# A change to a kernel

A Trainium2 kernel in raw Bass for eight cores. Each change is traced through the code before it is run; then its result is given, and at the end why.

## The inputs

From the reference program:

~~~python
D_MODEL = 1024
BATCH = 8
SEQ = 2048
DEPTH = 1
D_MIX = D_MODEL
D_REC = D_MIX // 2
D_ATT = D_MIX - D_REC
N_LRU_BLOCKS = 8
LRU_BLOCK = D_REC // N_LRU_BLOCKS
LRU_C = 8.0
CONV_WIDTH = 4
HEAD_DIM = 64
N_HEADS = D_ATT // HEAD_DIM
DILATED_PATTERNS = ((128, 1), (512, 4), (2048, 16))
ROPE_THETA = 10000.0
NORM_EPS = 1e-6
NEG_INF = -1e30
D_IN_PROJ = 2 * D_REC + 4 * D_ATT
SPLIT_IDX = (D_REC, 2 * D_REC, 2 * D_REC + D_ATT, 2 * D_REC + 2 * D_ATT, 2 * D_REC + 3 * D_ATT)
def setup_inputs(seed: int = 0) -> dict:
    key = jax.random.key(seed)
    ks = jax.random.split(key, 20)
    D = D_MODEL
    nrm = lambda k, shape, fan_in: jax.random.normal(k, shape, jnp.float32) * fan_in ** -0.5
    x = jax.random.normal(ks[0], (BATCH, SEQ, D), jnp.float32)
    c = jax.random.normal(ks[1], (BATCH, D), jnp.float32)
    offsets = jax.random.randint(ks[2], (BATCH, 1), 0, 4096, dtype=jnp.int32)
    positions = offsets + jnp.arange(SEQ, dtype=jnp.int32)[None, :]
    w_ada = nrm(ks[3], (DEPTH, D, 3 * D), D) * 0.5
    b_ada = 0.02 * jax.random.normal(ks[4], (DEPTH, 3 * D), jnp.float32)
    norm_pre = 1.0 + 0.1 * jax.random.normal(ks[5], (DEPTH, D), jnp.float32)
    norm_post = 1.0 + 0.1 * jax.random.normal(ks[6], (DEPTH, D), jnp.float32)
    w_in = nrm(ks[7], (DEPTH, D, D_IN_PROJ), D)
    conv_w = nrm(ks[8], (DEPTH, CONV_WIDTH, D_REC), CONV_WIDTH)
    conv_b = 0.02 * jax.random.normal(ks[9], (DEPTH, D_REC), jnp.float32)
    w_rg_a = nrm(ks[10], (DEPTH, N_LRU_BLOCKS, LRU_BLOCK, LRU_BLOCK), LRU_BLOCK)
    b_rg_a = 0.02 * jax.random.normal(ks[11], (DEPTH, D_REC), jnp.float32)
    w_rg_x = nrm(ks[12], (DEPTH, N_LRU_BLOCKS, LRU_BLOCK, LRU_BLOCK), LRU_BLOCK)
    b_rg_x = 0.02 * jax.random.normal(ks[13], (DEPTH, D_REC), jnp.float32)
    a_c = jax.random.uniform(ks[14], (DEPTH, D_REC), jnp.float32, 0.9, 0.999)
    a_base = a_c ** (1.0 / LRU_C)
    lru_lambda = jnp.log(a_base) - jnp.log1p(-a_base)
    norm_rec = 1.0 + 0.1 * jax.random.normal(ks[15], (DEPTH, D_REC), jnp.float32)
    norm_att = 1.0 + 0.1 * jax.random.normal(ks[16], (DEPTH, D_ATT), jnp.float32)
    w_out = nrm(ks[17], (DEPTH, D_MIX, D), D_MIX)
    return {'x': x, 'c': c, 'positions': positions, 'w_ada': w_ada, 'b_ada': b_ada,
            'norm_pre': norm_pre, 'norm_post': norm_post, 'w_in': w_in, 'conv_w': conv_w,
            'conv_b': conv_b, 'w_rg_a': w_rg_a, 'b_rg_a': b_rg_a, 'w_rg_x': w_rg_x,
            'b_rg_x': b_rg_x, 'lru_lambda': lru_lambda, 'norm_rec': norm_rec,
            'norm_att': norm_att, 'w_out': w_out}
~~~

## The kernel

This version passes the check below. Parts that the changes do not touch are left out, as marked.

~~~python
import contextlib
import numpy as np
import concourse.bass as bass
import concourse.mybir as mybir
from concourse.ap import AP
from concourse.bass_utils import run_bass_kernel_spmd
F32 = mybir.dt.float32
BF16 = mybir.dt.bfloat16
I32 = mybir.dt.int32
ALU = mybir.AluOpType
AF = mybir.ActivationFunctionType
D = 1024
S = 2048
NB = 16
EPS = 1e-6
PI = float(np.pi)
def view(ap, dims, off=0):
    return AP(ap.tensor, ap.offset + off, [list(ap.ap[0])] + [list(d) for d in dims])
class Sems:
    def __init__(self, nc, st):
        self.nc, self.st, self.made = nc, st, {}
    def __call__(self, name):
        if name not in self.made:
            self.made[name] = self.st.enter_context(self.nc.semaphore(name))
        return self.made[name]
PP_C, PP_NPRE, PP_CONVW, PP_CONVB, PP_BA, PP_BX, PP_LAM, PP_NREC, PP_NATT, PP_INVF, PP_BSH, PP_BSC = 0, 8, 16, 32, 36, 40, 44, 48, 52, 56, 88, 96
NPP = 104
SM_SC, SM_G1, SM_SHIFT, SM_C4, SM_N4, SM_N8, SM_SS, SM_STD, SM_RSTD = 0, 8, 16, 24, 28, 32, 36, 52, 68
SM_CARRY, SM_ONE, SM_SSP, SM_STDP, SM_RSTDP, SM_POSF, SM_SP, SM_HB, SM_LNH = 84, 88, 96, 112, 128, 144, 160, 164, 172
FILL = [[("q", 2 * s), ("v", 2 * s), ("q", 2 * s + 1), ("v", 2 * s + 1)] for s in range(8)]
# ... lines 31 to 34 left out
NS = 16
QK = [f for slot in FILL for f in slot if f[0] in "qk"]
QKI = {f: i for i, f in enumerate(QK)}
XN_SLOT = {0: 1, 2: 2, 4: 3}
XT_SLOT = {1: 1, 3: 2, 5: 3}
GN_SLOT = 11
PROJ = [(s, p) for s in range(NS) for p in range(2 + len(FILL[s]))]
PROJI = {sp: n for n, sp in enumerate(PROJ)}
def build_program():
    nc = bass.Bass("TRN2", target_bir_lowering=False)
    x_d = nc.dram_tensor("x", [S, D], F32, kind="ExternalInput").ap()
    pp_d = nc.dram_tensor("pp", [128, NPP], F32, kind="ExternalInput").ap()
    pos_d = nc.dram_tensor("pos", [128, NB], I32, kind="ExternalInput").ap()
    wada_d = nc.dram_tensor("w_ada", [D, 3 * D], F32, kind="ExternalInput").ap()
    rows_d = nc.dram_tensor("rows", [1, 4 * D], F32, kind="ExternalInput").ap()
    wlru_d = nc.dram_tensor("w_lru", [8 * 128, D], F32, kind="ExternalInput").ap()
    watt_d = nc.dram_tensor("w_att", [4 * 128, 4 * D], F32, kind="ExternalInput").ap()
    wout_d = nc.dram_tensor("w_out", [D, D], F32, kind="ExternalInput").ap()
    wbd_d = nc.dram_tensor("wbd", [128, 8 * 128], F32, kind="ExternalInput").ap()
    mask_d = nc.dram_tensor("maskT", [128, 256], F32, kind="ExternalInput").ap()
    vscr_d = nc.dram_tensor("vscr", [S, 512], BF16, kind="Internal").ap()
    out_d = nc.dram_tensor("out", [S, D], F32, kind="ExternalOutput").ap()
    NW = 53000
    with contextlib.ExitStack() as st:
        big = st.enter_context(nc.sbuf_tensor("big", [128, NW], F32))
        ps = st.enter_context(nc.psum_tensor("ps", [128, 4096], F32))
        sem = Sems(nc, st)
        def bank(b, lo=0, hi=512, p0=0, p1=128):
            return ps[p0:p1, b * 512 + lo:b * 512 + hi]
        def bank16(b, p0=0, p1=128):
            return ps[p0:p1, b * 512:(b + 1) * 512].bitcast(BF16)
        cur = [0]
        def alloc(nwords):
            o = cur[0]
            cur[0] += nwords
            assert cur[0] <= NW, cur[0]
            return o
        def f32v(off, n, p0=0, p1=128):
            return big[p0:p1, off:off + n]
        def b16v(off, n, p0=0, p1=128):
            return big[p0:p1, off:off + n // 2].bitcast(BF16)
# ... lines 76 to 87 left out
        maskT = b16v(o_mask, 256)
# ... lines 89 to 91 left out
        ones32 = f32v(o_ones32, 128)
# ... lines 93 to 95 left out
        def smc(c0, n=1):
            return sm[:, c0:c0 + n]
        def ppc(c0, n=1):
            return pp[:, c0:c0 + n]
        o_hT = alloc(8 * S // 2)
# ... lines 101 to 109 left out
        WX = [b16v(o_WX + g * 2048, 8 * 512).rearrange("p (c k n) -> p c k n", c=4, k=8) for g in range(2)]
        WA = [b16v(o_WA + g * 2048, 8 * 512).rearrange("p (k n) -> p k n", k=8) for g in range(2)]
        W_OF = {"v": WA[0], "q": WA[1], "k": WA[0], "g": WA[1]}
        cosF = f32v(o_cs, NB * 32)
        sinS = f32v(o_cs + NB * 32, NB * 64)
        XA = [f32v(o_LT + cj * 516, 516) for cj in range(4)]
# ... lines 116 to 118 left out
        SGA = [b16v(o_t + 1024 + i * 256, 512) for i in range(3)]
        SQ = [b16v(o_t + 1792 + i * 256, 512) for i in range(4)]
        RBC = f32v(o_t + 2816, 512)
        QR = [b16v(o_t + 3328 + i * 256, 512) for i in range(2)]
        A2 = [f32v(o_t + 3840 + i * 512, 512) for i in range(2)]
        o_R = o_yT + 4096
        XC, II, RR, AA = [[f32v(o_R + (2 * g + i) * 512, 512) for i in range(2)] for g in range(4)]
        QT = b16v(o_QT, 4 * S).rearrange("p (j t) -> p j t", j=4)
        KT = b16v(o_KT, 4 * S).rearrange("p (j t) -> p j t", j=4)
# ... lines 128 to 130 left out
        wada_sl = [f32v(o, 2048) for o in o_wada]
        acc = f32v(o_R, 2048)
# ... lines 133 to 139 left out
        mask32 = f32v(o_mask32, 256)
        posi = big[:, o_ang + 2048:o_ang + 2048 + NB].bitcast(I32)
        ANG = f32v(o_ang, 512)
        KI = big[:, o_ang + 512:o_ang + 1024].bitcast(I32)
        KF = f32v(o_ang + 1024, 512)
        SN = f32v(o_ang + 1536, 512)
# ... lines 146 to 160 left out
        LD = [f32v(o_LD + s * 512, 512) for s in range(2)]
        TN = f32v(o_TN, 512)
        YB4 = [f32v(o_YB + s * 512, 512) for s in range(4)]
        SQ4 = [b16v(o_SQ + s * 256, 512) for s in range(4)]
        RB = f32v(o_RB, 512)
        TRI_LE = maskT[:, 0:128]
        TRI_GE = maskT[:, 128:256]
# ... lines 168 to 172 left out
        def before(s):
            return [QKI[f] for f in FILL[s - 1][2:] if f[0] in "qk"] if s >= 1 else []
        def here(s):
            return [QKI[f] for f in FILL[s][:2] if f[0] in "qk"] if s < NS else []
        def pbank(s, p):
            return bank(2 + PROJI[s, p] % 4)
        def gate_bank(s, g):
            return g if s < NS - 1 else 6 + g
        def projection_read(n):
            s, p = PROJ[n]
            if p < 2:
                return ("a_xa", s + 1) if p == 0 else ("a_ga", s + 1)
            kind, i = FILL[s][p - 2]
            if kind == "v":
                return "a_v", i + 1
            if kind == "g":
                return "a_gb", i + 1
            return "v_rot", 2 * QKI[kind, i] + 2
        TR = [("x", 0, 0), ("x", 0, 1)]
# ... lines 192 to 198 left out
        TRI = {u: i for i, u in enumerate(TR)}
        TRI["x", 0, 2], TRI["x", 0, 3] = -6, -5
        def tr_bank(u):
            return 6 + TRI[u] % 2 if TRI[u] >= 0 else 6 + TRI[u]
        def transpose_read(u):
            if u[0] == "x":
                return [("v_hT" if u[2] % 2 else "a_hT", 4 * u[1] + 2 * (u[2] // 2) + 2)]
            if u[0] == "gn":
                return [("v_gnb", u[1] + 1)]
            return [("a_qk", u[1] + 1)]
        items = [(c, j, k) for c in range(4) for j in range(4) for k in range(5) if not (c == 0 and k == 3)]
        NI = len(items)
# ... lines 211 to 245 left out
            else:
                for r in range(16):
                    mm.append((bank(bN, r, 512, r0, r1)[:, ::16], V3[:, r, h, :], Pt[pt][:, a, 32 * r:32 * r + 32], "N"))
                    mm.append((bank(bD, r, 512, r0, r1)[:, ::16], ones64, Pt[pt][:, a, 32 * r:32 * r + 32], "D"))
            return mm
        block = st.enter_context(nc.Block())
        @block.sync
        def _(sp):
            sp.dma_start(out=pp, in_=pp_d).then_inc(sem("ld_pp"), 16)
            def ld_ada(kc):
                sp.dma_start(out=wada_sl[kc], in_=wada_d[kc * 128:(kc + 1) * 128, 0:2 * D]).then_inc(sem("ld_wada%d" % kc), 16)
            def ld_x(blk):
                if blk >= 4:
                    sp.wait_ge(sem("v_xn"), blk - 3)
                sp.dma_start(out=xs[blk % 4], in_=x_d[blk * 128:(blk + 1) * 128, :]).then_inc(sem("ld_x%d" % (blk % 4)), 16)
            ld_ada(0)
            sp.dma_start(out=posi, in_=pos_d).then_inc(sem("ld_pos"), 16)
            ld_x(0)
            sp.dma_start(out=mask32, in_=mask_d).then_inc(sem("ld_mask"), 16)
            for t in range(1, 4):
                ld_ada(t)
                ld_x(t)
            for t in range(4, 8):
                ld_ada(t)
            sp.dma_start(out=wbd.rearrange("p g m -> p (g m)"), in_=wbd_d).then_inc(sem("ld_wbd"), 16)
            for t in range(4, NB):
                ld_x(t)
            sp.wait_ge(sem("v_xn"), NB)
            for kc in range(8):
                if kc >= 2:
                    sp.wait_ge(sem("v_accg"), kc - 1)
                sp.dma_start(out=wg_sl[kc % 2], in_=wada_d[kc * 128:(kc + 1) * 128, 2 * D:3 * D]).then_inc(sem("ld_wg%d" % (kc % 2)), 16)
            for i in range(2):
                sp.wait_ge(sem("v_accg"), 7 + i)
                sp.dma_start(out=wg_sl[i], in_=AP(rows_d.tensor, (2 + i) * D, [[0, 128], [1, D]])).then_inc(sem("ld_wg%d" % i), 16)
            sp.wait_ge(sem("a_v"), NB)
            sp.dma_start(out=vscr_d.rearrange("(b p) e -> p b e", p=128), in_=V1.rearrange("p b h m -> p b (h m)")).then_inc(sem("st_vscr"), 16)
            sp.wait_ge(sem("st_vscr"), 16)
            sp.wait_ge(sem("t_ga"), NS)
            sp.dma_start(out=V2.rearrange("p (n r) h m -> p n (r h m)", n=4),
                         in_=vscr_d.rearrange("(n i r) e -> i n (r e)", n=4, r=4)).then_inc(sem("ld_v2"), 16)
            sp.wait_ge(sem("t_gb"), 16)
            sp.dma_start(out=V3.rearrange("p b h m -> p b (h m)").rearrange("p b e -> p (b e)"),
                         in_=vscr_d.rearrange("(i r) e -> i (r e)", r=16)).then_inc(sem("ld_v3"), 16)
            sp.wait_ge(sem("t_s"), NI)
            for t in range(NB + 2):
                if t < NB:
                    if t >= 4:
                        sp.wait_ge(sem("p_add"), t - 3)
                    sp.dma_start(out=xs5[t % 4], in_=x_d[t * 128:(t + 1) * 128, :]).then_inc(sem("ld_xr%d" % (t % 4)), 16)
                blk = t - 2
                if blk >= 0:
                    sp.wait_ge(sem("p_add"), blk + 1)
                    sp.dma_start(out=out_d[blk * 128:(blk + 1) * 128, :], in_=T5[blk % 4]).then_inc(sem("st_out%d" % (blk % 4)), 16)
            for s in range(4):
                sp.wait_ge(sem("st_out%d" % s), 16 * (NB // 4))
        @block.gpsimd
        def _(pool):
            def load_x(g, cj):
                r0 = (g * 4 + cj) * 128
                pool.dma_start(out=WX[g][:, cj].rearrange("p k n -> p (k n)"), in_=wlru_d[r0:r0 + 128, :]).then_inc(sem("ld_p%s%d" % ("xg"[g], cj)), 16)
            def load_w(kind):
                r0 = "vqkg".index(kind) * 128
                pool.dma_start(out=W_OF[kind].rearrange("p k n -> p (k n)"), in_=watt_d[r0:r0 + 128, :]).then_inc(sem("ld_w" + kind), 16)
            c = sem("p_const")
            pool.memset(sm, 0.0).then_inc(c, 1)
            pool.wait_ge(c, 1)
            pool.memset(smc(SM_LNH), float(np.log(0.5))).then_inc(c, 1)
            pool.memset(ones32, 1.0).then_inc(c, 1)
            pool.memset(ident32, 0.0).then_inc(c, 1)
            pool.wait_ge(c, 4)
            pool.affine_select(out=ident32, in_=ident32, pattern=[[-1, 128]], compare_op=ALU.not_equal, fill=1.0,
                               base=0, channel_multiplier=1).then_inc(c, 1)
            pool.memset(onesb, 1.0).then_inc(c, 1)
            pool.memset(ones64, 1.0).then_inc(c, 1)
            pool.wait_ge(sem("ld_wada4"), 16)
            load_x(0, 0)
            load_x(1, 0)
            pool.wait_ge(sem("ld_wada6"), 16)
            load_w("v")
            load_w("q")
            for cj in range(1, 4):
                load_x(0, cj)
                load_x(1, cj)
            pool.wait_ge(sem("v_acc"), 8)
            for cj in range(4):
                pool.memset(XA[cj][:, 0:4], 0.0).then_inc(sem("p_xa0"), 1)
            def tail(s):
                X = XA[s % 4]
                pool.wait_ge(sem("v_conv"), 4 * s + 4)
                pool.tensor_copy(out=X[:, 1:4], in_=X[:, 513:516]).then_inc(sem("p_tail"), 1)
            for s in range(NS):
                if s == 7:
                    pool.wait_ge(sem("t_v"), NB)
# ... lines 340 to 358 left out
            for blk in range(NB):
                s = blk % 4
                pool.wait_ge(sem("v_t5"), blk + 1)
                pool.wait_ge(sem("ld_xr%d" % s), 16 * (blk // 4 + 1))
                pool.tensor_tensor(out=T5[s], in0=T5[s], in1=xs5[s], op=ALU.add).then_inc(sem("p_add"), 1)
        @block.tensor
        def _(pe):
            def turn(n):
                if n >= 4:
                    name, v = projection_read(n - 4)
                    pe.wait_ge(sem(name), v)
                return bank(2 + n % 4)
            def tr_turn(u):
                if TRI[u] >= 2:
                    for name, v in transpose_read(TR[TRI[u] - 2]):
                        pe.wait_ge(sem(name), v)
                return tr_bank(u)
            def x_transpose(tc, p):
                pe.wait_ge(sem("v_xn"), 4 * tc + 4)
                pb = bank16(tr_turn(("x", tc, p)))
                for b in range(4):
                    for kk in range(2):
                        ins = pe.transpose(out=pb[:, kk * 512 + b * 128:kk * 512 + (b + 1) * 128],
                                           in_=xn[b][:, (2 * p + kk) * 128:(2 * p + kk + 1) * 128], identity=ident)
                ins.then_inc(sem("t_xT"), 1)
            def ada_columns():
                pe.wait_ge(sem("v_acc"), 8)
                pe.wait_ge(sem("p_const"), 3)
                for i in range(16):
                    ins = pe.matmul(bank(5, i, i + 1), lhsT=acc[:, i * 128:(i + 1) * 128], rhs=ones32[:, 0:1], start=True, stop=True)
                ins.then_inc(sem("t_modc"), 1)
            def modulated(tc):
                pe.wait_ge(sem("a_hT"), 4 * tc + 4)
                pe.wait_ge(sem("v_hT"), 4 * tc + 4)
            def in_proj(g, s):
                tc, cj = s // 4, s % 4
                if s < 4:
                    pe.wait_ge(sem("ld_p%s%d" % ("xg"[g], cj)), 16)
                if cj == 0:
                    modulated(tc)
                o = turn(PROJI[s, g])
                for kc in range(8):
                    ins = pe.matmul(o, lhsT=WX[g][:, cj, kc, :], rhs=hT[:, kc, tc * 512:(tc + 1) * 512], start=(kc == 0), stop=(kc == 7))
                ins.then_inc(sem("t_ga" if g else "t_xa"), 1)
            def fill(s, p):
                kind, i = FILL[s][p]
                W_ = W_OF[kind]
                if i == 0:
                    pe.wait_ge(sem("ld_w" + kind), 16)
                if kind in "vq":
                    modulated(i // 4)
                o = turn(PROJI[s, 2 + p])
                if kind == "g":
                    cj, tc = i // 4, i % 4
                    for kc in range(8):
                        ins = pe.matmul(o, lhsT=W_[:, kc, cj * 128:(cj + 1) * 128], rhs=hT[:, kc, tc * 512:(tc + 1) * 512],
                                        start=(kc == 0), stop=(kc == 7))
                    ins.then_inc(sem("t_gb"), 1)
                else:
                    for kc in range(8):
                        ins = pe.matmul(o, lhsT=hT[:, kc, i * 128:(i + 1) * 128], rhs=W_[:, kc, :], start=(kc == 0), stop=(kc == 7))
                    ins.then_inc(sem("t_v" if kind == "v" else "t_qk"), 1)
            def qk_transpose(i):
                pe.wait_ge(sem("v_qr"), i + 1)
                pb = bank16(tr_turn(("qk", i)))
                for j in range(4):
                    ins = pe.transpose(out=pb[:, j * 128:(j + 1) * 128], in_=QR[i % 2][:, j * 128:(j + 1) * 128], identity=ident)
                ins.then_inc(sem("t_qT"), 1)
            def gates(s):
                cj = s % 4
                pe.wait_ge(sem("v_conv"), 4 * s + 4)
                for g in range(2):
                    if s == NS - 1:
                        pe.wait_ge(sem("a_qk"), len(QK))
                    elif s >= 1:
                        pe.wait_ge(sem("a_ri"), 2 * (s - 1) + g + 1)
                    if g == 0 and s >= 6 and (s - 6) % 4 == 0:
                        pe.wait_ge(sem("a_rbc"), 2 * ((s - 6) // 4) + 1)
                    pe.matmul(bank(gate_bank(s, g)), lhsT=wbd[:, g * 4 + cj, :], rhs=XC[s % 2], start=True, stop=True).then_inc(sem("t_gate"), 1)
            def lru_ss(tc, b):
                pe.wait_ge(sem("a_sq"), 4 * tc + 4)
                pe.wait_ge(sem("a_ri"), 2 * (4 * tc + 5) + 1 if b == 0 else 2 * NS)
                for cj in range(4):
                    ins = pe.matmul(bank(b), lhsT=onesb, rhs=SQ[cj], start=(cj == 0), stop=(cj == 3))
                ins.then_inc(sem("t_ss"), 1)
            def gate_sum(h):
                pe.wait_ge(sem("v_accg"), 8)
                pe.matmul(bank(tr_turn(("gn", h))), lhsT=ones32, rhs=gn_bc[:, h * 512:(h + 1) * 512], start=True, stop=True).then_inc(sem("t_gn"), 1)
            pe.wait_ge(sem("v_const"), 1)
            for p in range(4):
                x_transpose(0, p)
            ada_columns()
            pe.wait_ge(sem("ld_wbd"), 16)
            for s in range(NS):
                if s >= 1:
                    gates(s - 1)
                if s < NS:
                    in_proj(0, s)
                    in_proj(1, s)
                    for p in range(2):
                        if s in XT_SLOT:
# ... lines 460 to 476 left out
            def scores(i):
# ... lines 478 to 486 left out
                for idx in range(len(sp[0])):
                    for a in range(2):
                        (lh, rh, lo, hi) = sp[a][idx]
                        ins = pe.matmul(bank(sb_ + a, lo, hi), lhsT=lh, rhs=rh, start=True, stop=True)
                ins.then_inc(sem("t_s"), 1)
            def values(i):
                c, j, kind = items[i]
# ... lines 494 to 512 left out
                for idx in range(len(mms[0])):
                    for a in range(2):
                        (of, lh, rh, what) = mms[a][idx]
                        ins = pe.matmul(of, lhsT=lh, rhs=rh, start=fresh[what, a], stop=False, skip_group_check=True)
                        fresh[what, a] = False
                ins.then_inc(sem("t_pv"), 1)
            def att_ss(i):
                c, j, kind = items[i]
                if kind != 4 or j != 3:
                    return
                pe.wait_ge(sem("p_sqs"), 4 * c + 4)
                for jj in range(4):
                    ins = pe.matmul(bank(7), lhsT=onesb, rhs=SQ4[jj], start=(jj == 0), stop=(jj == 3))
                ins.then_inc(sem("t_ssb"), 1)
            pe.wait_ge(sem("a_qk"), len(QK))
            pe.wait_ge(sem("v_gnb"), 2)
# ... lines 529 to 541 left out
            for blk in range(NB):
# ... lines 543 to 545 left out
                for h in range(2):
                    for ec in range(8):
                        ins = pe.matmul(bank(b0 + h), lhsT=yT[:, ec, blk * 128:(blk + 1) * 128], rhs=woutb[:, ec, h * 512:(h + 1) * 512],
                                        start=(ec == 0), stop=(ec == 7))
                ins.then_inc(sem("t_out"), 1)
        @block.scalar
        def _(act):
            act.wait_ge(sem("ld_pp"), 16)
            act.wait_ge(sem("p_const"), 2)
            act.activation(out=smc(SM_SC, 8), in_=ppc(PP_C, 8), func=AF.Silu).then_inc(sem("a_sc"), 1)
            act.activation(out=smc(SM_SP, 4), in_=ppc(PP_LAM, 4), func=AF.Exp, scale=-1.0).then_inc(sem("a_sp"), 1)
            act.wait_ge(sem("a_sp"), 1)
            act.activation(out=smc(SM_SP, 4), in_=smc(SM_SP, 4), func=AF.Ln, bias=1.0).then_inc(sem("a_sp"), 1)
            def x_square(tc, bs):
                if tc >= 1:
                    act.wait_ge(sem("t_xT"), 4 * tc)
                for b in bs:
                    act.wait_ge(sem("ld_x%d" % b), 16 * (tc + 1))
                    act.activation(out=xn[b], in_=xs[b], func=AF.Square, accum_out=smc(SM_SS + 4 * tc + b)).then_inc(sem("a_ss"), 1)
            def x_rstd(tc):
                act.wait_ge(sem("a_ss"), 4 * tc + 4)
                act.activation(out=smc(SM_STD + 4 * tc, 4), in_=smc(SM_SS + 4 * tc, 4), func=AF.Ln, scale=1.0 / D, bias=EPS).then_inc(sem("a_std"), 1)
                act.wait_ge(sem("a_std"), tc + 1)
                act.activation(out=smc(SM_RSTD + 4 * tc, 4), in_=smc(SM_STD + 4 * tc, 4), func=AF.Exp, scale=-0.5).then_inc(sem("a_rstd"), 1)
            def hT_even(tc, ps_):
                for p in ps_:
                    act.wait_ge(sem("t_xT"), 4 * tc + p + 1)
                    for kk in range(2):
                        kc = 2 * p + kk
                        act.activation(out=hT[:, kc, tc * 512:(tc + 1) * 512], in_=bank16(tr_bank(("x", tc, p)))[:, kk * 512:(kk + 1) * 512],
                                       func=AF.Identity, scale=smc(SM_G1 + kc), bias=smc(SM_SHIFT + kc)).then_inc(sem("a_hT"), 1)
            x_square(0, range(4))
            x_rstd(0)
            act.wait_ge(sem("v_ang"), 9)
            act.activation(out=SN, in_=ANG, func=AF.Sin).then_inc(sem("a_sin"), 1)
            act.wait_ge(sem("v_g1"), 3)
            hT_even(0, (0, 2))
            act.wait_ge(sem("v_ang"), 14)
            act.wait_ge(sem("v_trig"), 2)
            act.activation(out=SN, in_=ANG, func=AF.Sin).then_inc(sem("a_sin"), 1)
            def evac_xa(s):
                X = XA[s % 4]
                act.wait_ge(sem("t_xa"), s + 1)
                if s < 4:
                    act.wait_ge(sem("p_xa0"), 4)
                else:
                    act.wait_ge(sem("p_tail"), s - 3)
                act.activation(out=X[:, 4:516], in_=pbank(s, 0), func=AF.Copy).then_inc(sem("a_xa"), 1)
            def silu_ga(s):
                act.wait_ge(sem("t_ga"), s + 1)
                if s >= 3:
                    act.wait_ge(sem("v_y"), s - 2)
                act.activation(out=SGA[s % 3], in_=pbank(s, 1), func=AF.Silu).then_inc(sem("a_ga"), 1)
            def lru_gates(s):
                cj = s % 4
                act.wait_ge(sem("t_gate"), 2 * s + 1)
                if s >= 2:
                    act.wait_ge(sem("v_y"), s - 1)
                act.activation(out=RR[s % 2], in_=bank(gate_bank(s, 0)), func=AF.Tanh, scale=0.5, bias=smc(SM_HB + cj)).then_inc(sem("a_ri"), 1)
                act.wait_ge(sem("t_gate"), 2 * s + 2)
                act.activation(out=II[s % 2], in_=bank(gate_bank(s, 1)), func=AF.Tanh, scale=0.5, bias=smc(SM_HB + 4 + cj)).then_inc(sem("a_ri"), 1)
            def lru_decay(s):
                cj = s % 4
                act.wait_ge(sem("a_ri"), 2 * s + 1)
                if s >= 2:
                    act.wait_ge(sem("v_scan"), s - 1)
                act.activation(out=AA[s % 2], in_=RR[s % 2], func=AF.Exp, scale=smc(SM_N4 + cj), bias=smc(SM_N4 + cj)).then_inc(sem("a_aa"), 1)
                act.activation(out=A2[s % 2], in_=RR[s % 2], func=AF.Exp, scale=smc(SM_N8 + cj), bias=smc(SM_N8 + cj)).then_inc(sem("a_a2"), 1)
            def lru_tanh(s):
                cj = s % 4
                act.wait_ge(sem("a_ri"), 2 * s + 1)
                if s < NS - 1:
                    act.wait_ge(sem("a_a2"), s + 1)
                act.activation(out=RR[s % 2] if s < NS - 1 else T2, in_=RR[s % 2], func=AF.Tanh, scale=smc(SM_C4 + cj), bias=smc(SM_C4 + cj)).then_inc(sem("a_tt"), 1)
            def lru_sqrt(s):
                B = A2[s % 2]
                act.wait_ge(sem("v_a2"), s + 1)
                act.activation(out=B, in_=B, func=AF.Ln).then_inc(sem("a_ln"), 1)
                act.wait_ge(sem("a_ln"), 2 * s + 1)
                act.activation(out=B, in_=B, func=AF.Exp, scale=0.5, bias=smc(SM_LNH)).then_inc(sem("a_ln"), 1)
            def lru_square(s):
                tc, cj = s // 4, s % 4
                act.wait_ge(sem("v_y"), s + 1)
                if tc >= 1:
                    act.wait_ge(sem("t_ss"), tc)
                act.activation(out=SQ[cj], in_=yT[:, cj, tc * 512:(tc + 1) * 512], func=AF.Square).then_inc(sem("a_sq"), 1)
            def lru_rstd(tc, b):
                act.wait_ge(sem("t_ss"), tc + 1)
                if tc >= 1:
                    act.wait_ge(sem("v_yT"), 4 * tc)
                act.activation(out=RBC, in_=bank(b), func=AF.Ln, scale=1.0 / 512, bias=EPS).then_inc(sem("a_rbc"), 1)
                act.wait_ge(sem("a_rbc"), 2 * tc + 1)
                act.activation(out=RBC, in_=RBC, func=AF.Exp, scale=-0.5).then_inc(sem("a_rbc"), 1)
            def evac_v(s, ps_):
                for p in ps_:
                    kind, blk = FILL[s][p]
                    if kind == "v":
                        act.wait_ge(sem("t_v"), blk + 1)
                        act.activation(out=V1[:, blk].rearrange("p h m -> p (h m)"), in_=pbank(s, 2 + p), func=AF.Copy).then_inc(sem("a_v"), 1)
            def silu_gb(s, ps_):
                for p in ps_:
                    kind, i = FILL[s][p]
                    if kind == "g":
                        cj, tc = i // 4, i % 4
                        act.wait_ge(sem("t_gb"), i + 1)
                        act.wait_ge(sem("v_xn"), NB)
                        if i >= 8:
                            act.wait_ge(sem("v_gnb"), 4)
                        act.activation(out=sgb[:, cj, tc * 512:(tc + 1) * 512], in_=pbank(s, 2 + p), func=AF.Silu).then_inc(sem("a_gb"), 1)
            def evac_qk(i):
                kind, blk = QK[i]
                act.wait_ge(sem("t_qT"), i + 1)
                act.activation(out=(QT if kind == "q" else KT)[:, :, blk * 128:(blk + 1) * 128],
                               in_=bank16(tr_bank(("qk", i)))[:, 0:512].rearrange("p (j t) -> p j t", j=4), func=AF.Copy).then_inc(sem("a_qk"), 1)
# ... lines 660 to 700 left out
            def att_exp(i):
                pt = i % 5
                sb_ = (i % 2) * 2
                act.wait_ge(sem("t_s"), i + 1)
                if i >= 5:
                    act.wait_ge(sem("t_pv"), i - 4)
                act.activation(out=Pt[pt], in_=view(ps[:, sb_ * 512:sb_ * 512 + 1], [[512, 2], [1, 512]]), func=AF.Exp,
                               scale=0.125).then_inc(sem("a_e"), 1)
            def att_recip(i):
                c, j, kind = items[i]
                if kind != 4:
                    return
                pair = c * 4 + j
                par = pair % 2
                act.wait_ge(sem("t_pv"), i + 1)
                if pair >= 2:
                    act.wait_ge(sem("v_tn"), pair - 1)
                act.activation(out=LD[par], in_=bank(5 + 2 * par), func=AF.Ln).then_inc(sem("a_ld"), 1)
                act.wait_ge(sem("a_ld"), 2 * pair + 1)
                act.activation(out=LD[par], in_=LD[par], func=AF.Exp, scale=-1.0).then_inc(sem("a_ld"), 1)
            def att_rms(i):
                c, j, kind = items[i]
                if kind != 4 or j != 3:
                    return
                act.wait_ge(sem("t_ssb"), c + 1)
                if c >= 1:
                    act.wait_ge(sem("v_yb"), 4 * c)
                act.activation(out=RB, in_=bank(7), func=AF.Ln, scale=1.0 / 512, bias=EPS).then_inc(sem("a_rb"), 1)
                act.wait_ge(sem("a_rb"), 2 * c + 1)
                act.activation(out=RB, in_=RB, func=AF.Exp, scale=-0.5).then_inc(sem("a_rb"), 1)
# ... lines 731 to 750 left out
                b0 = (blk % 2) * 2
                act.wait_ge(sem("t_out"), blk + 1)
                act.activation(out=junk5, in_=ps[:, b0 * 512:b0 * 512 + 1024], func=AF.Square, accum_out=smc(SM_SSP + blk)).then_inc(sem("a_ssp"), 1)
                act.wait_ge(sem("a_ssp"), blk + 1)
                act.activation(out=smc(SM_STDP + blk), in_=smc(SM_SSP + blk), func=AF.Sqrt, scale=1.0 / D, bias=EPS).then_inc(sem("a_stdp"), 1)
        @block.vector
        def _(dve):
            dve.wait_ge(sem("p_const"), 5)
            dve.tensor_copy(out=ident, in_=ident32).then_inc(sem("v_const"), 1)
            dve.wait_ge(sem("ld_mask"), 16)
            dve.tensor_copy(out=maskT, in_=mask32).then_inc(sem("v_const"), 1)
            dve.wait_ge(sem("a_sp"), 2)
            for c0, f in ((SM_C4, 4.0), (SM_N4, -4.0), (SM_N8, -8.0)):
                dve.tensor_scalar(out=smc(c0, 4), in0=smc(SM_SP, 4), scalar1=f, scalar2=None, op0=ALU.mult).then_inc(sem("v_c8"), 1)
            dve.tensor_scalar(out=smc(SM_HB, 8), in0=ppc(PP_BA, 8), scalar1=0.5, scalar2=None, op0=ALU.mult).then_inc(sem("v_c8"), 1)
            def x_norm(tc):
                dve.wait_ge(sem("a_rstd"), tc + 1)
                for b in range(4):
                    dve.tensor_scalar(out=xn[b], in0=xs[b], scalar1=smc(SM_RSTD + 4 * tc + b), scalar2=None, op0=ALU.mult).then_inc(sem("v_xn"), 1)
            def ada_sum(kc):
                dve.wait_ge(sem("ld_wada%d" % kc), 16)
                if kc == 0:
                    dve.wait_ge(sem("a_sc"), 1)
                    dve.tensor_scalar(out=acc, in0=wada_sl[0], scalar1=smc(SM_SC), scalar2=None, op0=ALU.mult).then_inc(sem("v_acc"), 1)
                else:
                    dve.wait_ge(sem("v_acc"), kc)
                    dve.scalar_tensor_tensor(out=acc, in0=wada_sl[kc], scalar=smc(SM_SC + kc), in1=acc, op0=ALU.mult, op1=ALU.add).then_inc(sem("v_acc"), 1)
            def hT_odd(tc, ps_):
                for p in ps_:
                    dve.wait_ge(sem("t_xT"), 4 * tc + p + 1)
                    for kk in range(2):
                        kc = 2 * p + kk
                        dve.tensor_scalar(out=hT[:, kc, tc * 512:(tc + 1) * 512], in0=bank16(tr_bank(("x", tc, p)))[:, kk * 512:(kk + 1) * 512],
                                          scalar1=smc(SM_G1 + kc), scalar2=smc(SM_SHIFT + kc), op0=ALU.mult, op1=ALU.add).then_inc(sem("v_hT"), 1)
            for kc in range(3):
                ada_sum(kc)
            ada_sum(3)
            x_norm(0)
            for kc in range(4, 8):
                ada_sum(kc)
            ang = sem("v_ang")
            C1 = 6.28125
            C2 = 2.0 * np.pi - 6.28125
            dve.wait_ge(sem("ld_pos"), 16)
            dve.tensor_copy(out=smc(SM_POSF, NB), in_=posi).then_inc(sem("v_posf"), 1)
            dve.wait_ge(sem("ld_pp"), 16)
            dve.wait_ge(sem("v_posf"), 1)
            dve.tensor_tensor(out=ANG.rearrange("p (b f) -> p b f", b=NB), in0=view(smc(SM_POSF, NB), [[1, NB], [0, 32]]),
                              in1=view(ppc(PP_INVF, 32), [[0, NB], [1, 32]]), op=ALU.mult).then_inc(ang, 1)
            dve.wait_ge(ang, 1)
            dve.tensor_scalar(out=KI, in0=ANG, scalar1=1.0 / (2 * PI), scalar2=None, op0=ALU.mult).then_inc(ang, 1)
            dve.wait_ge(ang, 2)
            dve.tensor_copy(out=KF, in_=KI).then_inc(ang, 1)
            dve.wait_ge(ang, 3)
            dve.scalar_tensor_tensor(out=ANG, in0=KF, scalar=-C1, in1=ANG, op0=ALU.mult, op1=ALU.add).then_inc(ang, 1)
            dve.wait_ge(ang, 4)
            dve.scalar_tensor_tensor(out=ANG, in0=KF, scalar=-float(C2), in1=ANG, op0=ALU.mult, op1=ALU.add).then_inc(ang, 1)
            def wrap(n):
                dve.wait_ge(ang, n)
                dve.tensor_scalar(out=KF, in0=ANG, scalar1=PI, scalar2=-2 * PI, op0=ALU.is_gt, op1=ALU.mult).then_inc(ang, 1)
                dve.wait_ge(ang, n + 1)
                dve.tensor_tensor(out=ANG, in0=ANG, in1=KF, op=ALU.add).then_inc(ang, 1)
                dve.wait_ge(ang, n + 2)
                dve.tensor_scalar(out=KF, in0=ANG, scalar1=-PI, scalar2=2 * PI, op0=ALU.is_lt, op1=ALU.mult).then_inc(ang, 1)
                dve.wait_ge(ang, n + 3)
                dve.tensor_tensor(out=ANG, in0=ANG, in1=KF, op=ALU.add).then_inc(ang, 1)
            wrap(5)
            dve.wait_ge(sem("t_modc"), 1)
            dve.tensor_tensor(out=smc(SM_SHIFT, 8), in0=bank(5, 0, 8), in1=ppc(PP_BSH, 8), op=ALU.add).then_inc(sem("v_g1"), 1)
            dve.scalar_tensor_tensor(out=smc(SM_G1, 8), in0=bank(5, 8, 16), scalar=1.0, in1=ppc(PP_BSC, 8), op0=ALU.add, op1=ALU.add).then_inc(sem("v_g1"), 1)
            dve.wait_ge(sem("v_g1"), 2)
            dve.tensor_tensor(out=smc(SM_G1, 8), in0=smc(SM_G1, 8), in1=ppc(PP_NPRE, 8), op=ALU.mult).then_inc(sem("v_g1"), 1)
            dve.wait_ge(sem("v_g1"), 3)
            hT_odd(0, (1, 3))
            dve.wait_ge(sem("a_sin"), 1)
            dve.tensor_scalar(out=sinS3[:, :, 0:32], in0=sin3, scalar1=-1.0, scalar2=None, op0=ALU.mult).then_inc(sem("v_trig"), 1)
            dve.tensor_copy(out=sinS3[:, :, 32:64], in_=sin3).then_inc(sem("v_trig"), 1)
            dve.tensor_scalar(out=ANG, in0=ANG, scalar1=PI / 2, scalar2=None, op0=ALU.add).then_inc(ang, 1)
            wrap(10)
            dve.wait_ge(sem("a_sin"), 2)
            dve.tensor_copy(out=cosF, in_=SN).then_inc(sem("v_trig"), 1)
            def conv(s):
                cj = s % 4
                X, C_ = XA[cj], XC[s % 2]
                dve.wait_ge(sem("a_xa"), s + 1)
                if s >= 2:
                    dve.wait_ge(sem("t_gate"), 2 * (s - 1))
                    dve.wait_ge(sem("v_u"), 2 * (s - 2) + 1)
                dve.tensor_scalar(out=C_, in0=X[:, 4:516], scalar1=ppc(PP_CONVW + cj * 4 + 3), scalar2=ppc(PP_CONVB + cj),
                                  op0=ALU.mult, op1=ALU.add).then_inc(sem("v_conv"), 1)
                for n, k in enumerate((2, 1, 0)):
                    dve.wait_ge(sem("v_conv"), 4 * s + n + 1)
                    dve.scalar_tensor_tensor(out=C_, in0=X[:, 1 + k:513 + k], scalar=ppc(PP_CONVW + cj * 4 + k), in1=C_,
                                             op0=ALU.mult, op1=ALU.add).then_inc(sem("v_conv"), 1)
            def lru_input(s):
                TT = RR[s % 2] if s < NS - 1 else T2
                dve.wait_ge(sem("a_tt"), s + 1)
                dve.wait_ge(sem("a_a2"), s + 1)
                dve.scalar_tensor_tensor(out=A2[s % 2], in0=A2[s % 2], scalar=1.0, in1=TT, op0=ALU.add, op1=ALU.mult).then_inc(sem("v_a2"), 1)
                dve.wait_ge(sem("v_a2"), s + 1)
                dve.wait_ge(sem("a_ri"), 2 * s + 2)
                dve.scalar_tensor_tensor(out=TT, in0=II[s % 2], scalar=1.0, in1=XC[s % 2], op0=ALU.add, op1=ALU.mult).then_inc(sem("v_u"), 1)
            def lru_scan(s):
                tc, cj = s // 4, s % 4
                TT, H = RR[s % 2] if s < NS - 1 else T2, II[s % 2]
# ... lines 856 to 861 left out
                dve.tensor_tensor_scan(out=H, data0=AA[s % 2], data1=TT, initial=0.0 if tc == 0 else smc(SM_CARRY + cj), op0=ALU.mult,
                                       op1=ALU.add).then_inc(sem("v_scan"), 1)
                dve.wait_ge(sem("v_scan"), s + 1)
                dve.tensor_copy(out=smc(SM_CARRY + cj), in_=H[:, 511:512]).then_inc(sem("v_carry"), 1)
# ... lines 866 to 870 left out
            def lru_norm(tc):
                dve.wait_ge(sem("a_rbc"), 2 * tc + 2)
                for cj in range(4):
                    y = yT[:, cj, tc * 512:(tc + 1) * 512]
                    dve.scalar_tensor_tensor(out=y, in0=y, scalar=ppc(PP_NREC + cj), in1=RBC, op0=ALU.mult, op1=ALU.mult).then_inc(sem("v_yT"), 1)
            def rotary(i):
                kind, blk = QK[i]
# ... lines 878 to 891 left out
                if i >= 2:
                    dve.wait_ge(sem("t_qT"), i - 1)
                dve.tensor_tensor(out=QR[i % 2], in0=T1, in1=T2, op=ALU.add).then_inc(sem("v_qr"), 1)
            def gate_part(kc):
                dve.wait_ge(sem("ld_wg%d" % (kc % 2)), 16 * (kc // 2 + 1))
                if kc == 0:
                    dve.tensor_scalar(out=gn_bc, in0=wg_sl[0], scalar1=smc(SM_SC), scalar2=None, op0=ALU.mult).then_inc(sem("v_accg"), 1)
                else:
                    dve.wait_ge(sem("v_accg"), kc)
                    dve.scalar_tensor_tensor(out=gn_bc, in0=wg_sl[kc % 2], scalar=smc(SM_SC + kc), in1=gn_bc, op0=ALU.mult, op1=ALU.add).then_inc(sem("v_accg"), 1)
            def gate_row():
                for h in range(2):
                    g = gn_bc[:, h * 512:(h + 1) * 512]
                    dve.wait_ge(sem("t_gn"), h + 1)
                    dve.wait_ge(sem("ld_wg0"), 80)
                    dve.tensor_tensor(out=g, in0=bank(tr_bank(("gn", h))), in1=wg_sl[0][:, h * 512:(h + 1) * 512], op=ALU.add).then_inc(sem("v_gnb"), 1)
                for h in range(2):
                    g = gn_bc[:, h * 512:(h + 1) * 512]
                    dve.wait_ge(sem("v_gnb"), h + 1)
                    dve.wait_ge(sem("ld_wg1"), 80)
                    dve.tensor_tensor(out=g, in0=g, in1=wg_sl[1][:, h * 512:(h + 1) * 512], op=ALU.mult).then_inc(sem("v_gnb"), 1)
# ... lines 913 to 936 left out
            def att_mask(i):
                c, j, kind = items[i]
                pt = i % 5
                if kind == 4:
                    mview = view(TRI_LE[:, 32 * c:32 * c + 1], [[0, 2], [0, 16], [1, 32]])
                    pv = Pt[pt].rearrange("p a (r i) -> p a r i", r=16)
                else:
                    mview = view((TRI_LE if kind in (0, 2) else TRI_GE)[:, 0:1], [[0, 2], [0, 4], [1, 128]])
                    pv = Pt[pt].rearrange("p a (u q) -> p a u q", u=4)
                dve.wait_ge(sem("a_e"), i + 1)
                dve.tensor_tensor(out=pv, in0=pv, in1=mview, op=ALU.mult).then_inc(sem("v_p"), 1)
            def att_norm(i):
                c, j, kind = items[i]
                if kind != 4:
                    return
                pair = c * 4 + j
                par = pair % 2
                dve.wait_ge(sem("a_ld"), 2 * pair + 2)
                if pair >= 1:
                    dve.wait_ge(sem("p_yb"), pair)
                dve.tensor_tensor(out=TN, in0=bank(4 + 2 * par), in1=LD[par], op=ALU.mult).then_inc(sem("v_tn"), 1)
            def att_rms(i):
                c, j, kind = items[i]
                if kind != 4 or j != 3:
                    return
                dve.wait_ge(sem("a_rb"), 2 * c + 2)
                dve.wait_ge(sem("v_y"), NS)
                for jj in range(4):
                    dve.scalar_tensor_tensor(out=yT[:, 4 + jj, c * 512:(c + 1) * 512], in0=YB4[jj], scalar=ppc(PP_NATT + jj), in1=RB,
                                             op0=ALU.mult, op1=ALU.mult).then_inc(sem("v_yb"), 1)
# ... lines 967 to 991 left out
_CACHE = {}
def kernel(x, c, positions, w_ada, b_ada, norm_pre, norm_post, w_in, conv_w, conv_b,
           w_rg_a, b_rg_a, w_rg_x, b_rg_x, lru_lambda, norm_rec, norm_att, w_out):
    x = np.asarray(x, np.float32)
    B = x.shape[0]
# ... lines 997 to 1004 left out
        for cj in range(4):
# ... lines 1006 to 1011 left out
    maskT = np.concatenate([(pidx <= q128), (pidx >= q128)], axis=1).astype(np.float32)
# ... lines 1013 to 1041 left out
~~~

## The check

Each version is built for the chip and then run in the instruction-level simulator with its race detector on. The run must end, and the outputs must be finite and agree with the reference within bounds. A version can fail by a data race, a semaphore race, a deadlock, NaN or inf, wrong values, a read of memory that it has not written, or a refusal by the build. The simulator fills memory that was never written with NaN and refuses most reads of bytes that still belong to an earlier tile.

## Change 1, to the kernel above

~~~diff
--- before.py
+++ after.py
@@ -252,21 +252,21 @@
         @block.sync
         def _(sp):
             sp.dma_start(out=pp, in_=pp_d).then_inc(sem("ld_pp"), 16)
-            def ld_ada(kc):
-                sp.dma_start(out=wada_sl[kc], in_=wada_d[kc * 128:(kc + 1) * 128, 0:2 * D]).then_inc(sem("ld_wada%d" % kc), 16)
+            def ld_ada(h, kc):
+                sp.dma_start(out=wada_sl[kc][:, h * D:(h + 1) * D], in_=wada_d[kc * 128:(kc + 1) * 128, h * D:(h + 1) * D]).then_inc(sem("ld_wada%d" % (8 * h + kc)), 16)
             def ld_x(blk):
                 if blk >= 4:
                     sp.wait_ge(sem("v_xn"), blk - 3)
                 sp.dma_start(out=xs[blk % 4], in_=x_d[blk * 128:(blk + 1) * 128, :]).then_inc(sem("ld_x%d" % (blk % 4)), 16)
-            ld_ada(0)
             sp.dma_start(out=posi, in_=pos_d).then_inc(sem("ld_pos"), 16)
-            ld_x(0)
-            sp.dma_start(out=mask32, in_=mask_d).then_inc(sem("ld_mask"), 16)
-            for t in range(1, 4):
-                ld_ada(t)
+            for t in range(4):
+                ld_ada(0, t)
                 ld_x(t)
             for t in range(4, 8):
-                ld_ada(t)
+                ld_ada(0, t)
+            for t in range(8):
+                ld_ada(1, t)
+            sp.dma_start(out=mask32, in_=mask_d).then_inc(sem("ld_mask"), 16)
             sp.dma_start(out=wbd.rearrange("p g m -> p (g m)"), in_=wbd_d).then_inc(sem("ld_wbd"), 16)
             for t in range(4, NB):
                 ld_x(t)
@@ -318,16 +318,17 @@
                                base=0, channel_multiplier=1).then_inc(c, 1)
             pool.memset(onesb, 1.0).then_inc(c, 1)
             pool.memset(ones64, 1.0).then_inc(c, 1)
-            pool.wait_ge(sem("ld_wada4"), 16)
+            pool.wait_ge(sem("ld_wada5"), 16)
             load_x(0, 0)
             load_x(1, 0)
-            pool.wait_ge(sem("ld_wada6"), 16)
+            pool.wait_ge(sem("ld_wada11"), 16)
+            load_w("q")
+            pool.wait_ge(sem("ld_wada14"), 16)
             load_w("v")
-            load_w("q")
             for cj in range(1, 4):
                 load_x(0, cj)
                 load_x(1, cj)
-            pool.wait_ge(sem("v_acc"), 8)
+            pool.wait_ge(sem("v_acc"), 16)
             for cj in range(4):
                 pool.memset(XA[cj][:, 0:4], 0.0).then_inc(sem("p_xa0"), 1)
             def tail(s):
@@ -381,11 +382,11 @@
                         ins = pe.transpose(out=pb[:, kk * 512 + b * 128:kk * 512 + (b + 1) * 128],
                                            in_=xn[b][:, (2 * p + kk) * 128:(2 * p + kk + 1) * 128], identity=ident)
                 ins.then_inc(sem("t_xT"), 1)
-            def ada_columns():
-                pe.wait_ge(sem("v_acc"), 8)
+            def ada_columns(h):
+                pe.wait_ge(sem("v_acc"), 8 * h + 8)
                 pe.wait_ge(sem("p_const"), 3)
-                for i in range(16):
-                    ins = pe.matmul(bank(5, i, i + 1), lhsT=acc[:, i * 128:(i + 1) * 128], rhs=ones32[:, 0:1], start=True, stop=True)
+                for i in range(8):
+                    ins = pe.matmul(bank(4 + h, i, i + 1), lhsT=acc[:, h * D + i * 128:h * D + (i + 1) * 128], rhs=ones32[:, 0:1], start=True, stop=True)
                 ins.then_inc(sem("t_modc"), 1)
             def modulated(tc):
                 pe.wait_ge(sem("a_hT"), 4 * tc + 4)
@@ -394,10 +395,12 @@
                 tc, cj = s // 4, s % 4
                 if s < 4:
                     pe.wait_ge(sem("ld_p%s%d" % ("xg"[g], cj)), 16)
-                if cj == 0:
+                if cj == 0 and s > 0:
                     modulated(tc)
                 o = turn(PROJI[s, g])
                 for kc in range(8):
+                    if s == 0 and g == 0 and kc % 2 == 0:
+                        pe.wait_ge(sem("v_hT" if kc % 4 else "a_hT"), 2 * (kc // 4) + 2)
                     ins = pe.matmul(o, lhsT=WX[g][:, cj, kc, :], rhs=hT[:, kc, tc * 512:(tc + 1) * 512], start=(kc == 0), stop=(kc == 7))
                 ins.then_inc(sem("t_ga" if g else "t_xa"), 1)
             def fill(s, p):
@@ -447,7 +450,8 @@
             pe.wait_ge(sem("v_const"), 1)
             for p in range(4):
                 x_transpose(0, p)
-            ada_columns()
+            ada_columns(0)
+            ada_columns(1)
             pe.wait_ge(sem("ld_wbd"), 16)
             for s in range(NS):
                 if s >= 1:
@@ -574,15 +578,15 @@
                         kc = 2 * p + kk
                         act.activation(out=hT[:, kc, tc * 512:(tc + 1) * 512], in_=bank16(tr_bank(("x", tc, p)))[:, kk * 512:(kk + 1) * 512],
                                        func=AF.Identity, scale=smc(SM_G1 + kc), bias=smc(SM_SHIFT + kc)).then_inc(sem("a_hT"), 1)
-            x_square(0, range(4))
-            x_rstd(0)
             act.wait_ge(sem("v_ang"), 9)
             act.activation(out=SN, in_=ANG, func=AF.Sin).then_inc(sem("a_sin"), 1)
-            act.wait_ge(sem("v_g1"), 3)
-            hT_even(0, (0, 2))
             act.wait_ge(sem("v_ang"), 14)
             act.wait_ge(sem("v_trig"), 2)
             act.activation(out=SN, in_=ANG, func=AF.Sin).then_inc(sem("a_sin"), 1)
+            x_square(0, range(4))
+            x_rstd(0)
+            act.wait_ge(sem("v_g1"), 3)
+            hT_even(0, (0, 2))
             def evac_xa(s):
                 X = XA[s % 4]
                 act.wait_ge(sem("t_xa"), s + 1)
@@ -757,8 +761,6 @@
         def _(dve):
             dve.wait_ge(sem("p_const"), 5)
             dve.tensor_copy(out=ident, in_=ident32).then_inc(sem("v_const"), 1)
-            dve.wait_ge(sem("ld_mask"), 16)
-            dve.tensor_copy(out=maskT, in_=mask32).then_inc(sem("v_const"), 1)
             dve.wait_ge(sem("a_sp"), 2)
             for c0, f in ((SM_C4, 4.0), (SM_N4, -4.0), (SM_N8, -8.0)):
                 dve.tensor_scalar(out=smc(c0, 4), in0=smc(SM_SP, 4), scalar1=f, scalar2=None, op0=ALU.mult).then_inc(sem("v_c8"), 1)
@@ -767,14 +769,16 @@
                 dve.wait_ge(sem("a_rstd"), tc + 1)
                 for b in range(4):
                     dve.tensor_scalar(out=xn[b], in0=xs[b], scalar1=smc(SM_RSTD + 4 * tc + b), scalar2=None, op0=ALU.mult).then_inc(sem("v_xn"), 1)
-            def ada_sum(kc):
-                dve.wait_ge(sem("ld_wada%d" % kc), 16)
+            def ada_sum(h, kc):
+                a = acc[:, h * D:(h + 1) * D]
+                w = wada_sl[kc][:, h * D:(h + 1) * D]
+                dve.wait_ge(sem("ld_wada%d" % (8 * h + kc)), 16)
                 if kc == 0:
                     dve.wait_ge(sem("a_sc"), 1)
-                    dve.tensor_scalar(out=acc, in0=wada_sl[0], scalar1=smc(SM_SC), scalar2=None, op0=ALU.mult).then_inc(sem("v_acc"), 1)
+                    dve.tensor_scalar(out=a, in0=w, scalar1=smc(SM_SC), scalar2=None, op0=ALU.mult).then_inc(sem("v_acc"), 1)
                 else:
-                    dve.wait_ge(sem("v_acc"), kc)
-                    dve.scalar_tensor_tensor(out=acc, in0=wada_sl[kc], scalar=smc(SM_SC + kc), in1=acc, op0=ALU.mult, op1=ALU.add).then_inc(sem("v_acc"), 1)
+                    dve.wait_ge(sem("v_acc"), 8 * h + kc)
+                    dve.scalar_tensor_tensor(out=a, in0=w, scalar=smc(SM_SC + kc), in1=a, op0=ALU.mult, op1=ALU.add).then_inc(sem("v_acc"), 1)
             def hT_odd(tc, ps_):
                 for p in ps_:
                     dve.wait_ge(sem("t_xT"), 4 * tc + p + 1)
@@ -782,12 +786,6 @@
                         kc = 2 * p + kk
                         dve.tensor_scalar(out=hT[:, kc, tc * 512:(tc + 1) * 512], in0=bank16(tr_bank(("x", tc, p)))[:, kk * 512:(kk + 1) * 512],
                                           scalar1=smc(SM_G1 + kc), scalar2=smc(SM_SHIFT + kc), op0=ALU.mult, op1=ALU.add).then_inc(sem("v_hT"), 1)
-            for kc in range(3):
-                ada_sum(kc)
-            ada_sum(3)
-            x_norm(0)
-            for kc in range(4, 8):
-                ada_sum(kc)
             ang = sem("v_ang")
             C1 = 6.28125
             C2 = 2.0 * np.pi - 6.28125
@@ -815,20 +813,33 @@
                 dve.wait_ge(ang, n + 3)
                 dve.tensor_tensor(out=ANG, in0=ANG, in1=KF, op=ALU.add).then_inc(ang, 1)
             wrap(5)
-            dve.wait_ge(sem("t_modc"), 1)
-            dve.tensor_tensor(out=smc(SM_SHIFT, 8), in0=bank(5, 0, 8), in1=ppc(PP_BSH, 8), op=ALU.add).then_inc(sem("v_g1"), 1)
-            dve.scalar_tensor_tensor(out=smc(SM_G1, 8), in0=bank(5, 8, 16), scalar=1.0, in1=ppc(PP_BSC, 8), op0=ALU.add, op1=ALU.add).then_inc(sem("v_g1"), 1)
-            dve.wait_ge(sem("v_g1"), 2)
-            dve.tensor_tensor(out=smc(SM_G1, 8), in0=smc(SM_G1, 8), in1=ppc(PP_NPRE, 8), op=ALU.mult).then_inc(sem("v_g1"), 1)
-            dve.wait_ge(sem("v_g1"), 3)
-            hT_odd(0, (1, 3))
+            ada_sum(0, 0)
+            ada_sum(0, 1)
             dve.wait_ge(sem("a_sin"), 1)
             dve.tensor_scalar(out=sinS3[:, :, 0:32], in0=sin3, scalar1=-1.0, scalar2=None, op0=ALU.mult).then_inc(sem("v_trig"), 1)
             dve.tensor_copy(out=sinS3[:, :, 32:64], in_=sin3).then_inc(sem("v_trig"), 1)
             dve.tensor_scalar(out=ANG, in0=ANG, scalar1=PI / 2, scalar2=None, op0=ALU.add).then_inc(ang, 1)
             wrap(10)
+            for kc in range(2, 6):
+                ada_sum(0, kc)
             dve.wait_ge(sem("a_sin"), 2)
             dve.tensor_copy(out=cosF, in_=SN).then_inc(sem("v_trig"), 1)
+            for kc in range(6, 8):
+                ada_sum(0, kc)
+            x_norm(0)
+            for kc in range(8):
+                ada_sum(1, kc)
+                if kc == 3:
+                    dve.wait_ge(sem("t_modc"), 1)
+                    dve.tensor_tensor(out=smc(SM_SHIFT, 8), in0=bank(4, 0, 8), in1=ppc(PP_BSH, 8), op=ALU.add).then_inc(sem("v_g1"), 1)
+            dve.wait_ge(sem("t_modc"), 2)
+            dve.scalar_tensor_tensor(out=smc(SM_G1, 8), in0=bank(5, 0, 8), scalar=1.0, in1=ppc(PP_BSC, 8), op0=ALU.add, op1=ALU.add).then_inc(sem("v_g1"), 1)
+            dve.wait_ge(sem("v_g1"), 2)
+            dve.tensor_tensor(out=smc(SM_G1, 8), in0=smc(SM_G1, 8), in1=ppc(PP_NPRE, 8), op=ALU.mult).then_inc(sem("v_g1"), 1)
+            dve.wait_ge(sem("v_g1"), 3)
+            hT_odd(0, (1, 3))
+            dve.wait_ge(sem("ld_mask"), 16)
+            dve.tensor_copy(out=maskT, in_=mask32).then_inc(sem("v_const"), 1)
             def conv(s):
                 cj = s % 4
                 X, C_ = XA[cj], XC[s % 2]
~~~

### Trace

1. The diff, hunk by hunk.
- SP: `ld_ada(h, kc)` loads half slots of `wada_sl`, on `ld_wada0..15`; `mask32` moves behind all sixteen.
- Pool: waits become `ld_wada5`, `ld_wada11`, `ld_wada14`, and `load_w("q")` precedes `load_w("v")`; the `XA` memset waits `v_acc` 16.
- PE `ada_columns(h)`: 8 columns into bank 4 + h, two increments of `t_modc`.
- PE `in_proj`: for s = 0, waits on `a_hT`/`v_hT` per kc pair instead of `modulated(0)`. The prologue calls `ada_columns` twice.
- ACT: both `Sin` activations go before `x_square(0)` and `hT_even(0)`.
- DVE: the mask copy moves to the end of the prologue; `ada_sum(h, kc)` works on halves of `acc`; angles go first; SHIFT is computed inside the second half.

2. Slices of the halved load. For h=0, kc=0: words 0..1023 of `wada_sl[0]` from columns 0..1023, semaphore `ld_wada0`. For h=0, kc=7: `ld_wada7`. For h=1, kc=0: words 1024..2047 from columns 1024..2047, `ld_wada8`. For h=1, kc=7: `ld_wada15`. Each semaphore has one DMA and receives 16 once, so `wait_ge(..., 16)` means all of that DMA landed, as the Trainium skill's DMA page requires. The slots are eight distinct views with no reuse, so these loads need no wait.

3. The sum. h=0: kc=0 writes `acc[:, 0:1024]` and increments to 1; kc=1 waits `v_acc` 1; kc=7 waits 7 and reaches 8. h=1: kc=0 writes `acc[:, 1024:2048]` without reading it and reaches 9; kc=1 waits 8+1 = 9; kc=7 waits 15 and reaches 16. Only DVE increments `v_acc`. Every accumulating read has its producer's wait, including each same-engine dependence.

4. Can PE read `acc` while DVE writes it? `ada_columns(0)` waits 8 and reads words 0..1023 while DVE writes 1024..2047: disjoint. `ada_columns(1)` waits 16 and reads from `D + i * 128`, up to 2047. The later reuse of `acc` as `XC` and `II` follows `conv(0)` and the gates, which depend on hT and thus on `t_modc` 2. Closed by `pe.wait_ge(sem("v_acc"), 8 * h + 8)`.

5. PSUM. Each matmul into bank 4 or 5 is a one-column single group with `start=True`; a later start clears bits, not data, by the Trainium skill's PSUM page. DVE reads bank 4 after `t_modc` 1 while PE may write bank 5: different banks. DVE reads bank 5 after `t_modc` 2.
The next PE users are projections n=0 in bank 2, n=1 in 3, n=2 in 4, n=3 in 5, and `turn` adds no wait for n < 4. Does n=2 overwrite bank 4 before SHIFT is read? By then PE has waited `v_hT` 4 inside n=0; `hT_odd` comes after all of SHIFT and G1 on DVE, with `v_g1` 3 waited. Both banks are free by then.

6. The new hT waits. s=0, g=0: kc=0 waits `a_hT` 2; kc=2 waits `v_hT` 2; kc=4 waits `a_hT` 4; kc=6 waits `v_hT` 4. ACT writes kc 0,1 (p=0), then 4,5 (p=2); DVE writes 2,3 (p=1), then 6,7 (p=3). The counts match in each trip. For s=0, g=1 `modulated` is skipped, but PE has already passed all four waits. At s=4 `cj == 0 and s > 0` holds and `modulated(1)` runs, needing 8 and 8. The bank 2 group stays open across the waits, with nothing else written there.

7. Deadlock, walked by engine. DVE needs `p_const` 5, `a_sp` 2, `ld_pos`, `ld_pp`; it brings `v_ang` to 9, then does sums 0 and 1. ACT, after its `a_sp` work, waits `v_ang` 9, runs the first Sin, and gives `a_sin` 1. DVE writes both `sinS3` halves (`v_trig` 2), adds pi/2 (`v_ang` 10), and wraps to 14. ACT runs the second Sin, then squares. DVE does sums 2..5, waits `a_sin` 2, copies `cosF`, does 6 and 7, and waits `a_rstd` 1, which ACT gives without further DVE help.
`x_norm(0)` gives `v_xn` 4; PE transposes into banks 6, 7, 0, 1, then `ada_columns(0)` finds `v_acc` 8. DVE at h=1, kc=3 waits `t_modc` 1, which needs no later DVE work. Sum 7 gives 16, PE gives `t_modc` 2, then `v_g1` 3 releases ACT.
SP waits first at `ld_x(4)`, with mask and wbd already issued. No cycle appears.

8. Angle hazards. `ANG` is rewritten by the pi/2 add only after `wait_ge(sem("a_sin"), 1)`; the second Sin overwrites `SN` only after `v_trig` 2, so both `sin3` reads are over. `cosF` is read from `SN` after `a_sin` 2. `wrap(10)` waits 10..13 in turn and ends at 14, the value ACT needs.

9. `v_g1`: SHIFT takes it to 1, the first G1 to 2, the product waits 2 and takes it to 3. All three are DVE increments, and no other engine waits below 3 in the printed lines. `x_square` accumulates into `SM_SS` columns, disjoint from SHIFT and G1.

10. Removed and moved pool waits. The `ld_wada` waits order Pool only after DMAs, never after a DVE read, so changing them removes no reader protection. `load_w("q")` and `load_w("v")` write different `WA` halves, and `fill` waits on each own semaphore. The `XA` memset now follows 16 sums, covering the last `wada_sl` read; `evac_xa(0)` waits `p_xa0` 4.

11. Does moving work break an overlay? `ANG`, `KI`, `KF`, `SN` are now written before or among the sums, and `mask32` is read after `hT_odd(0)`. `o_ang`, `o_mask32` and `o_wada` are assigned in left-out lines of `kernel`. `mask32` and `posi` were already loaded without waiting beside wada and x, so those are disjoint. At the new mask copy, ACT may already run `evac_xa(0)`, `silu_ga(0)` or `evac_v`; an overlay there would race, as would `ANG` over a wada slot. The printed lines show no such overlap, so no fault can be claimed.

12. mask consumers: PE needs only `v_const` 1, still the ident copy. `maskT` is read by `att_mask` on DVE far later, behind many semaphore waits such as `a_e`.

13. Weighing. Counts, banks and halves all agree, and no cycle exists. The riskiest new access is PE's streaming read of hT in `in_proj(0, 0)`, closed by the per-pair wait on `v_hT`/`a_hT`. The residual doubt is the unseen placement of the angle and mask scratch. The forecast is a pass.

Verdict before the run: it passes the check (chance of passing: 77 in 100).

### Result

The version passed the check. It also gave the right result on a Trainium2 chip.

## Why change 1 passed

A near version failed with a semaphore race:

~~~text
SemaphoreRace: DVE (I-6134) waits for semaphore $102 ld_wada0 >= 16, which can be met by SP (I-48) (incremented it to 16) and also by SP (I-60) (incremented it to 32): on hardware the wait may pass after either.
~~~

From that version to this one:

~~~diff
--- before.py
+++ after.py
@@ -254,5 +254,5 @@
             sp.dma_start(out=pp, in_=pp_d).then_inc(sem("ld_pp"), 16)
             def ld_ada(h, kc):
-                sp.dma_start(out=wada_sl[kc][:, h * D:(h + 1) * D], in_=wada_d[kc * 128:(kc + 1) * 128, h * D:(h + 1) * D]).then_inc(sem("ld_wada%d" % kc), 16)
+                sp.dma_start(out=wada_sl[kc][:, h * D:(h + 1) * D], in_=wada_d[kc * 128:(kc + 1) * 128, h * D:(h + 1) * D]).then_inc(sem("ld_wada%d" % (8 * h + kc)), 16)
             def ld_x(blk):
                 if blk >= 4:
@@ -322,7 +322,7 @@
             load_x(0, 0)
             load_x(1, 0)
-            pool.wait_ge(sem("ld_wada3"), 32)
+            pool.wait_ge(sem("ld_wada11"), 16)
             load_w("q")
-            pool.wait_ge(sem("ld_wada6"), 32)
+            pool.wait_ge(sem("ld_wada14"), 16)
             load_w("v")
             for cj in range(1, 4):
@@ -773,5 +773,5 @@
                 a = acc[:, h * D:(h + 1) * D]
                 w = wada_sl[kc][:, h * D:(h + 1) * D]
-                dve.wait_ge(sem("ld_wada%d" % kc), 16 * (h + 1))
+                dve.wait_ge(sem("ld_wada%d" % (8 * h + kc)), 16)
                 if kc == 0:
                     dve.wait_ge(sem("a_sc"), 1)
~~~

The change splits each `wada_sl` load in two, so each slot now has two DMAs in flight, both issued by SP with no wait between them. The place most easily broken is the semaphore they signal. The near version put both halves on `"ld_wada%d" % kc`: for kc=0 each DMA added 16 to `ld_wada0`, so the h=0 DMA took it to 16 and the h=1 DMA to 32. The DVE wait `ld_wada0 >= 16` could then be met by either, and the message names exactly that pair: SP I-48 and SP I-60. The Trainium skill's DMA page gives the physical reason: the writes of two DMAs are not ordered by issue, each engine posts its own +1, and two in-flight DMAs sharing a semaphore can fill the count before the first has landed. DVE could then sum a half not yet fully loaded.

This version names the semaphore `"ld_wada%d" % (8 * h + kc)`: sixteen semaphores, one DMA each. `dve.wait_ge(sem("ld_wada%d" % (8 * h + kc)), 16)` is the full count of a single DMA, and Pool's waits become `ld_wada11` and `ld_wada14` at 16.

The rule comes from the message and the skill page. The kernel before the change had one DMA per `ld_wada` semaphore, eight in all, so it was protected in the same way.

The trace in hindsight. The forecast was right. Step 2 decided it: "Each semaphore has one DMA and receives 16 once", cited to the DMA page; this is the very property the near version lacked. Recounted, indices 0 to 15, `v_acc` 8 and 16, `v_ang` 9 and 14 and the four hT waits 2, 2, 4, 4 agree with the code. One detail is false: step 11 puts the assignments of `o_ang`, `o_mask32` and `o_wada` in left-out lines of `kernel`, the host function, but it is `build_program` that uses them, so its left-out lines are the ones to look in; nothing in the forecast turns on this. Step 11 rested on left-out lines (`o_ang`, `o_mask32`, `o_wada`); the pass shows no overlay fault in the simulator, and the stated right result on the chip is consistent with that.

To carry over. When one DMA is split into several that are in flight together, check that each has its own semaphore, or that each later one's increment is ordered after the wait or after the first one's increments, before accepting a wait for the first one's count.
